# A change to a kernel

A Trainium2 kernel in Tile. Each change is traced through the code before it is run; then its result is given, and at the end why.

## The inputs

From the reference program:

~~~python
D_MODEL = 1024
BATCH = 1
SEQ = 512
DEPTH = 2
ATT_WIDTH = D_MODEL // 2
HEAD_DIM = 128
ATT_HEADS = ATT_WIDTH // HEAD_DIM
ROT_DIM = HEAD_DIM // 4
ROPE_THETA = 500000.0
MOBA_BLOCK = 256
MOBA_TOPK = 3
Q_CHUNK = 128
POOL_WIDTH = D_MODEL // 2
POOL_WINDOWS = (2, 4, 8, 16)
POOL_GROUPS = len(POOL_WINDOWS)
POOL_GROUP_W = POOL_WIDTH // POOL_GROUPS
EVEN_IN = 4 * ATT_WIDTH + 2 * POOL_WIDTH
S5_WIDTH = D_MODEL // 2
S5_GROUP_IN = 16
S5_GROUPS = S5_WIDTH // S5_GROUP_IN
S5_STATE = 64
CONV_WIDTH = D_MODEL // 2
CONV_K = 31
ODD_IN = 2 * S5_WIDTH + 3 * CONV_WIDTH
N_EVEN = (DEPTH + 1) // 2
N_ODD = DEPTH // 2
EPS = 1e-6
NEG = -1e30
kernel_name = "hybrid_moba_pool_s5_conformer"
~~~

The reference program's inputs, by name, type and shape:

~~~text
x: float32 [1, 512, 1024]
pre_norm_g: float32 [2, 1024]
post_norm_g: float32 [2, 1024]
e_w_in: float32 [1, 1024, 3072]
e_pool_w: float32 [1, 4, 128, 128]
e_pool_scale: float32 [1, 512]
e_w_out: float32 [1, 1024, 1024]
o_w_in: float32 [1, 1024, 2560]
o_lam_re: float32 [1, 32, 64]
o_lam_im: float32 [1, 32, 64]
o_log_dt: float32 [1, 32]
o_b_re: float32 [1, 32, 64, 16]
o_b_im: float32 [1, 32, 64, 16]
o_c_re: float32 [1, 32, 16, 64]
o_c_im: float32 [1, 32, 16, 64]
o_d: float32 [1, 512]
o_glu_w: float32 [1, 512, 1024]
o_glu_b: float32 [1, 1024]
o_dw: float32 [1, 31, 512]
o_ln_g: float32 [1, 512]
o_ln_b: float32 [1, 512]
o_pw: float32 [1, 512, 512]
o_w_out: float32 [1, 1024, 1024]
~~~

## The kernel

This version passes the check below. Parts that the changes do not touch are left out, as marked.

~~~python
from collections import defaultdict
from contextlib import ExitStack, nullcontext
import math
import numpy as _np
import concourse.bacc as bacc
import concourse.bass as bass
import concourse.tile as tile
from concourse import mybir
from concourse._compat import with_exitstack
from concourse.bass_utils import run_bass_kernel_spmd
from concourse.masks import make_identity
F32 = mybir.dt.float32
F32R = mybir.dt.float32r
BF16 = mybir.dt.bfloat16
I32 = mybir.dt.int32
AF = mybir.ActivationFunctionType
ALU = mybir.AluOpType
AX = mybir.AxisListType
PSUM = bass.MemoryType.PSUM
DRAM = bass.MemoryType.DRAM
MUL, ADD, SUB, MAX, MIN = ALU.mult, ALU.add, ALU.subtract, ALU.max, ALU.min
T, D = 512, 1024
EPS = 1e-6
Q = 4
NCH = T // Q
NG, NS, NI = 32, 64, 16
GC = 8
NSET = NG // GC
KC = 31
WARM = 3
RND = 12582912.0
@with_exitstack
def tile_hybrid_trunk(ctx, tc, A):
    nc = tc.nc
    x, out = A["x"], A["out"]
    V, S, G = nc.vector, nc.scalar, nc.gpsimd
    const = ctx.enter_context(tc.tile_pool(name="const", bufs=1))
    hp = ctx.enter_context(tc.tile_pool(name="hp", bufs=2))
    xv = ctx.enter_context(tc.tile_pool(name="xv", bufs=8))
    wp = ctx.enter_context(tc.tile_pool(name="wp", bufs=4))
    sm = ctx.enter_context(tc.tile_pool(name="sm", bufs=8))
    pz = ctx.enter_context(tc.tile_pool(name="pz", bufs=4, space=PSUM))
    pt = ctx.enter_context(tc.tile_pool(name="pt", bufs=2, space=PSUM))
    dr = ctx.enter_context(tc.tile_pool(name="dr", bufs=8, space=DRAM))
    def f(ap):
        return ap.bitcast(F32)
    def tt(e, o, a, b, op):
        return e.tensor_tensor(o, a, b, op=op)
    def stt(e, o, a, s, b, op0, op1):
        e.scalar_tensor_tensor(o, a, s, b, op0=op0, op1=op1)
    def ts(e, o, a, s1, s2, op0, op1=None):
        if op1 is None:
            e.tensor_scalar(o, a, s1, None, op0=op0)
        else:
            e.tensor_scalar(o, a, s1, s2, op0=op0, op1=op1)
    def tcol(t):
        return slice(t * 128, (t + 1) * 128)
# ... lines 58 to 61 left out
    def rsqrt(v, n=1, t=None, seed=None):
        y = sm.tile([128, n], F32, tag=f"rsy{n}", name="rsy")
        if t is None:
            t = sm.tile([128, n], F32, tag=f"rst{n}", name="rst")
# ... lines 66 to 74 left out
    def root(v, bias, n=1):
        q, w, r = (sm.tile([128, n], F32, tag=f"{a}{n}", name=a) for a in ("rq", "rw", "rr"))
        S.activation(q, v, AF.Sqrt, bias=bias)
        ts(V, w, v, bias, -0.5, ADD, MUL)
        V.reciprocal(r, q)
        if n == 1:
            ts(V, q, r, w, r, MUL, MUL)
            ts(V, r, q, 1.5, r, ADD, MUL)
        else:
            stt(V, q, r, w, r, MUL, MUL)
            stt(V, r, q, 1.5, r, ADD, MUL)
        return r
    def mm3(p, sh, sl, mh, ml, start, stop):
        nc.tensor.matmul(p, sh, mh, start=start, stop=False)
        nc.tensor.matmul(p, sh, ml, start=False, stop=False)
        return nc.tensor.matmul(p, sl, mh, start=False, stop=stop)
    def split(hi, lo, src, eng=None):
        i = S.activation(hi, src, AF.Copy)
        tt(eng or V, lo, src, f(hi), SUB)
        return i
# ... lines 95 to 97 left out
    def wp_block():
        hi = wp.tile([128, 2, 512], F32R, tag="whi", name="whi")
        lo = wp.tile([128, 2, 512], F32R, tag="wlo", name="wlo")
        return hi, lo
    def add_group(name, ap, kord, segs, eng, gain=None, alloc=wp_block, by_input=False, by_output=False, j0=0):
        for j, k2 in enumerate(kord):
            index[name, j0 + j] = len(order)
            order.append((ap, k2, segs, eng, gain, alloc, by_input, by_output))
    def load(upto, parts=((0, 2),)):
        while loaded[0] < min(upto, len(order)):
            ap, k2, segs, *_, by_output = order[loaded[0]]
            b = Block()
            b.raw = wp.tile([128, 2, 512], F32, tag="raw", name="raw", bufs=3)
# ... lines 111 to 131 left out
    def prefetch(upto):
        while emitted[0] < min(upto, len(order)):
# ... lines 134 to 138 left out
            if gain is None and not by_input and not isinstance(hi, list):
                with tc.issue_after(hold[i]) if i in hold else nullcontext():
                    S.activation(hi, b.raw, AF.Copy)
                tt(eng, lo, b.raw, f(hi), SUB)
            for h in range(2):
# ... lines 144 to 147 left out
                elif isinstance(hi, list):
                    with tc.issue_after(hold[i]) if i in hold else nullcontext():
                        S.activation(hi[h], b.raw[:, h], AF.Copy)
                    tt(eng, lo[h], b.raw[:, h], f(hi[h]), SUB)
# ... lines 152 to 160 left out
    def wblock(name, j, ahead=3):
        i = index[name, j]
        prefetch(i + 1 + ahead)
        return blocks[i]
    after, last_mm = defaultdict(list), [None]
    def run_after(*key):
        for fn in after.pop(key, []):
            fn()
    def zbanks():
        return [pz.tile([128, 512], F32, tag="z", name="z") for _ in range(4)]
    def proj_t(name, sh, sl):
        z = zbanks()
        for j in range(4):
            w = wblock(name, j)
            for t in range(4):
                for i in range(2):
                    k = j * 2 + i
                    last_mm[0] = mm3(z[t], sh[k][:, tcol(t)], sl[k][:, tcol(t)], w.h[i], w.l[i], k == 0, k == 7).ins
            run_after(name, j)
        return z
    def proj_c(name, sh, sl, nk=8):
        z = zbanks()
        for j in range(nk // 2):
            proj_cols(z, name, j, 3, sh, sl, slice(0, T), nk)
            run_after(name, j)
        return z
    def proj_cols(z, name, j, ahead, sh, sl, hc, nk=8, ms=range(4)):
        w = wblock(name, j, ahead)
        for m in ms:
            for i in range(2):
                k = j * 2 + i
                b = mm3(z[m][:, hc], w.h[i][:, tcol(m)], w.l[i][:, tcol(m)], sh[k][:, hc], sl[k][:, hc],
                        k == 0, k == nk - 1)
        last_mm[0] = b.ins
    warm = const.tile([128, 1], F32, name="warm")
    V.memset(warm, 0.0)
    S.activation(warm, warm, AF.Square)
    ident = const.tile([128, 128], F32, name="ident")
    make_identity(nc, ident)
    l0 = ExitStack()
    ps = l0.enter_context(tc.tile_pool(name="ps", bufs=2, space=PSUM))
    wk = l0.enter_context(tc.tile_pool(name="wk", bufs=2))
    qp = l0.enter_context(tc.tile_pool(name="qp", bufs=5))
    l0p = {"pk": l0.enter_context(tc.tile_pool(name="pk", bufs=1))}
    pstk = ExitStack()
    pe = pstk.enter_context(tc.tile_pool(name="pe", bufs=1))
    def big():
        return qp.tile([128, 4, 512], F32, tag="qk", name="qk")
    def bigr():
        return qp.tile([128, 4, 512], F32R, tag="qk", name="qk")
    xa, xb = big(), big()
    xs0 = [(xx[:, 2 * i], xx[:, 2 * i + 1]) for xx in (xa, xb) for i in range(2)]
    def load_x(xs, t, hs=(0, 1)):
        for h in hs:
            nc.sync.dma_start(xs[h], x[0, tcol(t), h * 512:(h + 1) * 512])
    gcol = const.tile([128, 8], F32, name="gcol")
    gn = pe.tile([8, 128], F32, name="gn")
# ... lines 218 to 226 left out
    add_group("o00", A["e_w_out"][0], OK0, [(0, 512)], G)
    add_group("o01", A["e_w_out"][0], OK0, [(512, 512)], G, alloc=lambda: alt.pop(0)())
    alt = []
    add_group("sa", w1, K8, [(0, 256), (1024, 128), (1536, 128)], G, by_input=True)
    add_group("sb", w1, K8, [(256, 256), (1152, 128), (1664, 128)], G, by_input=True)
    add_group("ab1", w1, K8, [(1280, 256), (1792, 256)], G)
    add_group("gd", w1, K8, [(2048, 512)], G)
    add_group("gc", w1, K8, [(512, 512)], G)
    add_group("gl0", A["o_glu_w"][0], K4, [(0, 256), (512, 256)], G, by_output=True)
# ... lines 236 to 249 left out
    lamn = pe.tile([32, 2, 2, 64], F32, name="lamn")
    for i, nm in ((0, "o_lam_re"), (1, "o_lam_im")):
        nc.sync.dma_start(lamn[:, i], A[nm][0].unsqueeze(1).to_broadcast([32, 2, 64]))
    ldt = pe.tile([128, NG], F32, name="ldt")
# ... lines 254 to 256 left out
    cs = wk.tile([128, 4, 2, 32], F32, name="cs", bufs=1)
    nc.sync.dma_start(cs, A["rope"].rearrange("(t p) s c -> p t s c", p=128))
    mask = wk.tile([128, 128], F32, name="mask", bufs=1)
    nc.sync.dma_start(mask, A["mask"])
    def sumsq(src, jpool):
        ss = sm.tile([128, 1], F32, tag="ss", name="ss")
        jk = jpool.tile([128, 512], BF16, tag="junk", name="junk", bufs=1)
        S.activation(jk[:, 0:src.shape[-1]], src, AF.Square, scale=1.0 / 32.0, accum_out=ss)
        return ss
    def new_hT():
        hh = [hp.tile([128, 4, T], F32R, tag="hh", name=f"hh{k}") for k in range(2)]
        hl = [hp.tile([128, 4, T], F32R, tag="hl", name=f"hl{k}") for k in range(2)]
        return hh, hl
    def by_k(tiles):
        return [t[:, i] for t in tiles for i in range(4)]
    def to_hT(src, q, t, hh, hl):
        p = pt.tile([128, 4, 128], F32, tag="t", name="tp")
        for i in range(4):
            nc.tensor.transpose(p[:, i], src[:, tcol(i)], ident)
        return split(hh[q][:, :, tcol(t)], hl[q][:, :, tcol(t)], p)
    def wt():
        return wk.tile([128, 512], F32, tag="t", name="wt", bufs=5)
    p = pt.tile([128, 4, 128], F32, tag="t", name="tp")
    for _ in range(WARM):
        nc.tensor.matmul(p[:, 0], ident, ident, start=True, stop=True)
    p = pt.tile([128, 8], F32, tag="t", name="tp")
# ... lines 283 to 286 left out
    ssq = sm.tile([128, 2, 4], F32, tag="ssq", name="ssq", bufs=1)
    def hT0(t, qs):
        for q in qs:
            i = to_hT(xs0[t][q], q, t, *h0)
        return i.ins
    def ss0(t):
        for q in range(2):
            jk = wk.tile([128, 512], BF16, tag="junk", name="junk", bufs=1)
            S.activation(jk, xs0[t][q], AF.Square, scale=1.0 / 32.0, accum_out=ssq[:, q, t:t + 1])
    s2 = const.tile([128, 1], F32, name="s2")
    V.memset(s2[0:64], 1.0)
    V.memset(s2[64:128], -1.0)
    U = const.tile([128, 9, 2, 16], F32, name="U")
    rho = const.tile([128, NG], F32, name="rho")
    Pd, Gd = [], []
    Kd = dr.tile([NI, NG // 2, 2, Q, NI], F32, tag="kd", name="kd", bufs=1)
    par = {}
    def psm(name, n=NG):
        return pe.tile([128, n], F32, tag=name, name=name)
    def tmp():
        return pe.tile([128, NG], F32, tag="tmp", name="tmp", bufs=8)
    def e2k(tag, bufs=1):
        return pe.tile([128, 512], F32, tag=tag, name=tag, bufs=bufs)
# ... lines 310 to 357 left out
    def cmul(e, orr, oi, ar, ai, br, bi, x1, x2):
        tt(e, x1, ai, bi, MUL)
        tt(e, x2, ar, bi, MUL)
        tt(e, orr, ar, br, MUL)
        tt(e, orr, orr, x1, SUB)
        tt(e, oi, ai, br, MUL)
        tt(e, oi, oi, x2, ADD)
    DR = (slice(32, 64), slice(96, 128))
    def s5_loads():
        b1 = pe.tile([128, NG, NI], F32, name="b1")
        b2 = pe.tile([128, NG, NI], F32, name="b2")
        with nc.allow_non_contiguous_dma(reason="state-major parameters"):
            for dst, lo, nm in ((b1, 0, "o_b_re"), (b1, 64, "o_b_im"), (b2, 0, "o_b_im"), (b2, 64, "o_b_re")):
                nc.sync.dma_start(dst[lo:lo + 64], A[nm][0].rearrange("g p i -> p g i"))
        par.update(b1=b1, b2=b2)
    def s5_loads2():
        cn = e2k("e1", 2).rearrange("p (m a b) -> p m a b", m=4, a=2)
        for i, nm in ((0, "o_c_re"), (1, "o_c_im")):
            nc.sync.dma_start(cn[:, :, i], A[nm][0].rearrange("(m g) c p -> (g c) m p", m=4))
        dm = pe.tile([128, NG // 2, 2 * NI], F32, name="dm")
        for r in DR:
            nc.sync.dma_start(dm[r].rearrange("p g c -> p (g c)"), A["o_d"][0:1, :].broadcast_to([32, 512]))
        par.update(cn=cn, dm=dm)
    lam = pe.tile([128, 2, NG], F32, name="lam")
    def s5_lam():
        p = pt.tile([128, 2, NG], F32, tag="t", name="tp")
        for i in range(2):
            nc.tensor.transpose(p[:, i], lamn[:, i].rearrange("p a b -> p (a b)"), ident[0:32, 0:32])
        S.activation(lam, p, AF.Copy)
    def s5_small():
# ... lines 388 to 394 left out
        AR = pe.tile([128, Q + 1, NG], F32, name="AR")
        AI = pe.tile([128, Q + 1, NG], F32, name="AI")
# ... lines 397 to 430 left out
    def s5_bc():
        AR, AI, fr, fi = (par[n] for n in ("AR", "AI", "fr", "fi"))
        ct1 = pe.tile([128, NG, NI], F32, name="ct1")
        ct2 = pe.tile([128, NG, NI], F32, name="ct2")
        p = pt.tile([128, 512], F32, tag="t", name="tp")
        with tc.issue_after(q_end[0]):
            for m in range(4):
                nc.tensor.transpose(p[:, tcol(m)], par["cn"][:, m].rearrange("p a b -> p (a b)"), ident)
# ... lines 439 to 444 left out
        IC = pe.tile([128, 8, 128 + 2 * NI], F32, name="IC")
        G.tensor_copy(IC[:, :, 0:128], ident.unsqueeze(1).to_broadcast([128, 8, 128]))
        kk = pe.tile([128, NG // 2, 2 * NI], F32, name="kk")
        b1, b2 = par["b1"], par["b2"]
        def bc(ap):
            return ap.unsqueeze(2).to_broadcast([128, NG, NI])
# ... lines 451 to 457 left out
        GR = pe.tile([128, Q, NG], F32, name="GR")
        GI = pe.tile([128, Q, NG], F32, name="GI")
# ... lines 460 to 463 left out
    def s5_phasors():
        for k in range(9):
            uc, us = U[:, k, 0], U[:, k, 1]
            a1, a2 = (const.tile([128, 16], F32, tag=n, name=n, bufs=1) for n in ("pa1", "pa2"))
            if k:
                cmul(G, uc, us, U[:, k - 1, 0], U[:, k - 1, 1], U[:, k - 1, 0], U[:, k - 1, 1], a1, a2)
            tt(G, a1, uc, uc, MUL)
            tt(G, a2, us, us, MUL)
            tt(G, a1, a1, a2, ADD)
            ts(G, a1, a1, -0.5, 1.5, MUL, ADD)
            tt(G, uc, uc, a1, MUL)
            tt(G, us, us, a1, MUL)
    ev_, last_rope, q_end = {}, [None], [None]
    def s5_set_e(c):
# ... lines 478 to 482 left out
        with tc.issue_after(last_rope[0]) if c > 1 else nullcontext():
# ... lines 484 to 488 left out
            g1, g2 = (pe.tile([128, GC, Q, NI], F32, tag=n, name=n, bufs=b) for n, b in (("g1", 2), ("g2", 1)))
# ... lines 490 to 495 left out
        Gd.append(dr.tile([128, 512], F32, tag="gd", name="gd"))
        nc.sync.dma_start(Gd[c].rearrange("p (g q) -> p g q", g=GC), g1.rearrange("p g q i -> p g (q i)"))
    def s5_set_p(c):
# ... lines 499 to 501 left out
        for h in (0, 2):
            p = (ps if h else pt).tile([128, 2, 128 + 2 * NI], F32, tag="s" if h else "t", name="tp")
            with tc.issue_after(last_mm[0]) if c < 2 else nullcontext():
                for i in range(2):
                    nc.tensor.matmul(p[:, i], ev[:, h + i], IC[:, c % 2 * 4 + h + i], start=True, stop=True)
            S.activation(pv[:, h:h + 2], p[:, :, 0:128], AF.Copy)
            S.activation(kk[:, c * 4 + h:c * 4 + h + 2], p[:, :, 128:], AF.Copy)
        Pd.append(dr.tile([128, 512], F32, tag="pd", name="pd"))
        nc.sync.dma_start(Pd[c], pin)
        if c == NSET - 1:
            with nc.allow_non_contiguous_dma(reason="lag kernels"):
                for g, r in enumerate(DR):
                    o = slice(g * NI, g * NI + NI)
# ... lines 515 to 518 left out
    def late_loads():
        with tc.issue_after(ld_ins[0].ins):
            s5_loads()
        load(index["k", 2] + 1)
        with tc.issue_after(ld_ins[0].ins):
            s5_loads2()
    after["q", 0] += [late_loads]
    after["q", 0] += [s5_small, s5_phasors]
    after["v", 1] += [lambda: root0_row()]
    after["k", 0] += [s5_bc, lambda: s5_set_e(0)]
    after["k", 1] += [lambda: s5_set_e(1)]
    for c, key in enumerate((("v", 0), ("v", 0), ("v", 1), ("v", 2))):
        after[key] += [lambda c=c: s5_set_p(c)] + ([lambda c=c: s5_set_e(c + 2)] if c + 2 < NSET else [])
    def rope_evac(z, t):
        zv = z.rearrange("p (h d) -> p h d", h=4)
        q = wt().rearrange("p (h d) -> p h d", h=4)
        r = wk.tile([128, 4, 32], F32, tag="r", name="r")
        cosb = csr[:, t, 0].unsqueeze(1).to_broadcast([128, 4, 32])
        sinb = csr[:, t, 1].unsqueeze(1).to_broadcast([128, 4, 32])
        S.activation(q[:, :, 32:128], zv[:, :, 32:128], AF.Copy, scale=rc0[0][:, t:t + 1])
        tt(V, r[:, :, 0:16], zv[:, :, 16:32], sinb[:, :, 0:16], MUL)
        tt(V, r[:, :, 16:32], zv[:, :, 0:16], sinb[:, :, 16:32], MUL)
        tt(V, zv[:, :, 0:32], zv[:, :, 0:32], cosb, MUL)
        last_rope[0] = tt(V, q[:, :, 0:32], zv[:, :, 0:32], r, ADD).ins
        return q
    rc0 = []
    csf = cs.rearrange("p t s c -> p t (s c)")
    csr = cs
    rbc = wk.tile([128, T], F32, name="rbc", bufs=1)
    def root0():
        v = sm.tile([128, 4], F32, tag="v0", name="v0", bufs=1)
        stt(V, v, ssq[:, 0], EPS, ssq[:, 1], ADD, ADD)
        rc0.append(rsqrt(v, 4))
        tt(V, csf, csf, rc0[0].unsqueeze(2).to_broadcast([128, 4, 64]), MUL)
    def root0_row():
        p = pt.tile([128, 4, 128], F32, tag="t", name="tp")
        for t in range(4):
            nc.tensor.transpose(p[:, t], rc0[0][:, t:t + 1].to_broadcast([128, 128]), ident)
        S.activation(rbc, p.rearrange("p t n -> p (t n)"), AF.Copy)
    def q_first():
# ... lines 559 to 562 left out
        for st in steps:
# ... lines 564 to 568 left out
            elif st[0] == "x":
                with tc.issue_after(split0[2]):
                    ss0(st[1])
            elif st[0] == "h":
# ... lines 573 to 575 left out
            else:
                t, j = st
                for i in range(2):
                    k = j * 2 + i
                    last_mm[0] = mm3(z[t], h0h[k][:, tcol(t)], h0l[k][:, tcol(t)], w[j].h[i], w[j].l[i], k == 0, k == 7).ins
        q_end[0] = last_mm[0]
        return z
    qk = []
    for name, nxt in (("q", "k"), ("k", "v")):
# ... lines 585 to 588 left out
        def tr(t, qs=qs, th=th, tl=tl):
            p = pt.tile([128, 4, 128], F32, tag="t", name="tp")
            for h in range(4):
                nc.tensor.transpose(p[:, h], qs[t][:, h], ident)
            split(th[:, :, tcol(t)], tl[:, :, tcol(t)], p)
        after[nxt, 0] = [lambda tr=tr: (tr(0), tr(1))] + after[nxt, 0]
        after[nxt, 1] = [lambda tr=tr: (tr(2), tr(3))] + after[nxt, 1]
    qh, ql, kh, kl = qk
    scale = 1.0 / math.sqrt(128.0)
    Pn, Pt, vh, vl = {}, {}, [], []
    def open_l0():
        pstk.close()
        for nm in ("ph", "cp", "pu"):
            l0p[nm] = l0.enter_context(tc.tile_pool(name=nm, bufs=1))
    ATT = ((("v", 1), 0, 0), (("v", 2), 1, 0), (("v", 2), 0, 1),
           (("pg0", 0), 2, 0), (("pg0", 1), 1, 1), (("pg0", 1), 0, 2), (("pg0", 2), 2, 1), (("pg0", 3), 1, 2), (("pg0", 3), 0, 3),
           (("pg1", 0), 2, 2), (("pg1", 1), 1, 3), (("pg1", 2), 2, 3))
    def att_scores(h):
        for qi in range(4):
            nk = (qi + 1) * 128
            s = ps.tile([128, 512], F32, tag="s", name="s")
            mm3(s[:, :nk], qh[:, h, tcol(qi)], ql[:, h, tcol(qi)], kh[:, h, :nk], kl[:, h, :nk], True, True)
            tt(V, s[:, tcol(qi)], s[:, tcol(qi)], mask, ADD)
            m, nm, su, rs = (sm.tile([128, 1], F32, tag=n, name=n) for n in ("m", "nm", "su", "rs"))
            V.tensor_reduce(m, s[:, :nk], axis=AX.X, op=MAX)
            ts(V, nm, m, -scale, None, MUL)
            P = l0p["pk"].tile([128, 512], F32, tag="P", name="P", bufs=4)
# ... lines 616 to 619 left out
    def att_trans(h):
        for k in range(4):
            p = pt.tile([128, 512], F32, tag="t", name="tp")
            for qi in range(k, 4):
                nc.tensor.transpose(p[:, tcol(qi)], Pn[h, qi][:, tcol(k)], ident)
            ph = l0p["ph"].tile([128, 512 - 128 * k], F32R, tag=f"ph{k}", name="ph")
            pl = l0p["ph"].tile([128, 512 - 128 * k], F32R, tag=f"pl{k}", name="pl")
            split(ph, pl, p[:, k * 128:])
            Pt[h, k] = (ph, pl)
    att = []
    def att_pv(h):
        if not att:
            att.append(big())
        o = ps.tile([128, 512], F32, tag="s", name="o")
        for k in range(4):
            ph, pl = Pt[h, k]
            mm3(o[:, k * 128:], vh[k][:, tcol(h)], vl[k][:, tcol(h)], ph, pl, k == 0, k == 3)
        S.activation(att[0][:, h], o, AF.Copy)
    Td, tabs = dr.tile([2, 128, 16 * NCH], F32, tag="td", name="td", bufs=1), []
    def s5_tables():
        xx = l0p["cp"].tile([128, 2, 256], F32, name="xx")
        for h in range(2):
            c, s = (l0p["cp"].tile([128, 1024], F32, tag="ch", name="tab", bufs=4).rearrange("p (g c) -> p g c", c=NCH)
# ... lines 643 to 654 left out
    def tab_store(h):
        with tc.issue_after(ld_ins[0].ins):
            for i, w in enumerate(tabs[h]):
                nc.sync.dma_start(Td[i, :, h * 1024:h * 1024 + 1024], w.rearrange("p g c -> p (g c)"))
    after["v", 3] += [s5_tables]
    after["pg0", 3] += [lambda: tab_store(0)]
    after["pg1", 1] += [lambda: tab_store(1)]
    after["v", 2] += [open_l0]
    for key, fn, h in ATT:
        after[key] += [lambda fn=fn, h=h: (att_scores, att_trans, att_pv)[fn](h)]
    z = proj_t("v", h0h, h0l)
    for t in range(4):
        a = xv.tile([128, 512], F32R, tag="v", name="vh")
        b = xv.tile([128, 512], F32R, tag="v", name="vl")
        S.activation(a, z[t], AF.Copy, scale=rc0[0][:, t:t + 1])
# ... lines 670 to 673 left out
    pscale = const.tile([128, 4], F32, name="pscale")
    pwt = wt()
    pwh = pu.tile([128, 4, 128], F32R, name="pwh")
    pwl = pu.tile([128, 4, 128], F32R, name="pwl")
    rcnt = wk.tile([128, 4, 16], F32, name="rcnt", bufs=1)
    with nc.allow_non_contiguous_dma(reason="per-channel scales"):
        nc.sync.dma_start(pscale, A["e_pool_scale"][0].rearrange("(g p) -> p g", p=128))
    pwt = pwt.rearrange("p (g d) -> p g d", g=4)
# ... lines 682 to 686 left out
    def pool_branch(g, zg, zu):
        sgb[g] = pu.tile([128, 16 + 512], F32, tag="u", name="sgb", bufs=5)[:, 0:512]
        tt(V, sgb[g], zg, rbc, MUL)
        S.activation(sgb[g], sgb[g], AF.Silu)
        w = 2 << g
        u = pu.tile([128, 16 + 512], F32, tag="u", name="u", bufs=5)
# ... lines 693 to 696 left out
        while step < w:
            b = pu.tile([128, 16 + 512], F32, tag="u", name="ub", bufs=5)
# ... lines 699 to 706 left out
        mh = cp.tile([128, 512], F32R, tag="mh", name="mh")
        ml = cp.tile([128, 512], F32R, tag="ml", name="ml")
        split(mh, ml, m)
        ms[g] = (mh, ml)
    def pool_mm(g):
        y = ps.tile([128, 512], F32, tag="s", name="y")
        mm3(y, pwh[:, g], pwl[:, g], ms[g][0], ms[g][1], True, True)
        yc = wt()
        stt(V, yc, y, pscale[:, g:g + 1], sgb[g], MUL, MUL)
        chl = cp.tile([128, 1024], F32R, tag="ch", name="chl", bufs=4)
        ch[4 + g], cl[4 + g] = chl[:, 0:512], chl[:, 512:]
        split(ch[4 + g], cl[4 + g], yc)
    for n, nxt in ((0, "pg1"), (1, "ga")):
        z = proj_c(f"pg{n}", h0h, h0l)
        for i in range(2):
            g = 2 * n + i
            if g < 3:
                after[nxt, i] = [lambda g=g: pool_mm(g)] + after[nxt, i]
            pool_branch(g, z[i], z[2 + i])
    vec = const.tile([128, 4, 2], F32, name="vec")
    gb = const.tile([128, 8], F32, name="gb")
    dw = const.tile([128, 4, KC + 1], F32, name="dw")
    def conv_loads():
        par["dwn"] = pk.tile([128, 512], F32, tag="P", name="dwn", bufs=4)[0:KC]
        nc.sync.dma_start(par["dwn"], A["o_dw"][0])
        with nc.allow_non_contiguous_dma(reason="per-channel scales"):
            nc.sync.dma_start(vec[:, :, 0], A["o_ln_g"][0].rearrange("(m p) -> p m", p=128))
            nc.sync.dma_start(vec[:, :, 1], A["o_ln_b"][0].rearrange("(m p) -> p m", p=128))
            nc.sync.dma_start(gb, A["o_glu_b"][0].rearrange("(m p) -> p m", p=128))
    def conv_params():
        p = pt.tile([128, 4, KC + 1], F32, tag="t", name="tp")
        for m in range(4):
            nc.tensor.transpose(p[:, m, 0:KC], par["dwn"][:, tcol(m)], ident[0:KC, 0:KC])
        S.activation(dw[:, :, 0:KC], p[:, :, 0:KC], AF.Copy)
    gpost, gpre1 = [], []
    def load_gains():
        for lst, src in ((gpost, A["post_norm_g"][0:1]), (gpre1, A["pre_norm_g"][1:2])):
            for h in range(2):
                t_ = pk.tile([128, 512], F32, tag="P", name="gain", bufs=4)
                nc.sync.dma_start(t_, src[:, h * 512:(h + 1) * 512].broadcast_to([128, 512]))
                lst.append(t_)
    after["ga", 0] += [conv_loads]
    after["ga", 2] += [conv_params]
    after["ga", 2] += [load_gains]
    z = proj_c("ga", h0h, h0l)
    cah, cal = bigr(), bigr()
    for g in range(4):
        tt(V, z[g], z[g], rbc, MUL)
        if g == 1:
            pool_mm(3)
        S.activation(z[g], z[g], AF.Silu)
    for g in range(4):
        tt(V, z[g], z[g], att[0][:, g], MUL)
        ch[g], cl[g] = cah[:, g], cal[:, g]
        gated = split(ch[g], cl[g], z[g]).ins
        if g == 1:
            hold[index["o00", 3]] = gated
    for j in range(4):
        hold[index["o01", j]] = gated
    def out_mm(z, names, c, t, ch, cl, kord, ahead):
        for j, k2 in enumerate(kord):
            w = wblock(names, j, ahead(j))
            for i in range(2):
                k = k2 * 2 + i
                mm3(z, ch[k][:, tcol(t)], cl[k][:, tcol(t)], w.h[i][:, c], w.l[i][:, c],
                    j == 0 and i == 0, j == 3 and i == 1)
    alt += [lambda: (lambda a: (a[:, 0:2], a[:, 2:4]))(bigr()) for _ in range(3)]
    alt.append(lambda: [[pu.tile([128, 528], F32R, tag="u", name="ow", bufs=5)[:, 0:512] for _ in range(2)] for _ in range(2)])
    xt = [[xv.tile([128, 512], F32, tag="v", name="xh") for _ in range(2)] for _ in range(4)]
    with tc.issue_after(ld_ins[0].ins):
        for t in range(4):
            load_x(xt[t], t)
    h1 = new_hT()
    hh, hl = by_k(h1[0]), by_k(h1[1])
    full = slice(0, 512)
    def next_hT(t, xn):
        for q in range(2):
            to_hT(xn[q], q, t, *h1)
    def root2(ss):
        se = sm.tile([128, 1], F32, tag="se", name="se")
        ts(V, se, ss[0], EPS, None, ADD)
        return root(ss[1], se)
    def add_norm(t, yg, ss):
        r = root2(ss)
        ss = []
        for q in range(2):
            stt(V, yg[q], yg[q], r, xt[t][q], MUL, ADD)
            ss.append(sumsq(yg[q], wk))
            S.activation(xt[t][q], yg[q], AF.Copy)
        r = root2(ss)
        if t == 3:
            S.activation(warm, r, AF.Sigmoid)
        xn = [wt(), wt()]
        for q in range(2):
            stt(V, xn[q], yg[q], r, gpre1[q], MUL, MUL)
        return xn
    xns, yg, ss = [], defaultdict(list), defaultdict(list)
    z2 = [ps.tile([128, 512], F32, tag="s", name="z") for _ in range(2)]
    for j, k2 in enumerate(OK0):
        w = wblock("o00", j)
        for t in range(2):
            for i in range(2):
                k = k2 * 2 + i
                mm3(z2[t], ch[k][:, tcol(t)], cl[k][:, tcol(t)], w.h[i], w.l[i], j + i == 0, j == 3 and i == 1)
    for t, q in ((0, 0), (1, 0), (0, 1), (1, 1), (2, 0), (2, 1), (3, 0), (3, 1)):
        if t < 2 and not q:
            z = z2[t]
        else:
            z = (ps if t == 3 else pz).tile([128, 512], F32, tag="s" if t == 3 else "z", name="z")
            out_mm(z, f"o0{q}", full, t, ch, cl, OK0, lambda j: 3 - j)
        ss[t].append(sumsq(z, wk))
        yg[t].append(z)
        tt(V, z, z, gpost[q], MUL)
        if (t, q) == (3, 0):
            prefetch(index["sa", 0] + 4)
        if q:
            if t:
                next_hT(t - 1, xns[t - 1])
            xns.append(add_norm(t, yg[t], ss[t]))
    zb = zbanks()
    z_sa = zb[2:] + zb[:2]
    for j in range(4):
        proj_cols(z_sa, "sa", j, 3 - j, hh, hl, slice(0, 256))
        if j == 1:
            next_hT(3, xns[3])
    l0.close()
    l1 = ExitStack()
    l1s = ExitStack()
    pa = l1.enter_context(tc.tile_pool(name="pa", bufs=1, space=PSUM))
    ps = l1.enter_context(tc.tile_pool(name="ps1", bufs=1, space=PSUM))
    kp = l1.enter_context(tc.tile_pool(name="kp", bufs=4))
    sp = l1s.enter_context(tc.tile_pool(name="sp", bufs=1))
    sc = l1s.enter_context(tc.tile_pool(name="sc", bufs=2))
    def lt():
        return kp.tile([128, 512], F32, tag="lt", name="lt", bufs=4)
    ones = kp.tile([128, 128], F32, name="ones", bufs=1)
    V.memset(ones, 1.0 / 512.0)
    tb = sp.tile([128, NG // 2, 128], F32, name="tb")
    def toeplitz():
        G.memset(tb, 0.0)
        for g in range(2):
            for j in range(Q):
                i0 = (g * Q + j) * NI
                nc.sync.dma_start(tb[i0:i0 + NI, :, i0:g * 64 + 64], Kd[:, :, g, 0:Q - j].rearrange("i r q o -> i r (q o)"))
    sets, Ut, yb, yT = {}, {}, {}, [None] * 4
    def s5_load(m):
        p = sc.tile([128, 4, 128], F32, tag="p", name="pin", bufs=1)
        g = sc.tile([128, 8, 64], F32, tag="g", name="gout", bufs=1)
        nc.sync.dma_start(p.rearrange("p r n -> p (r n)"), Pd[m])
        nc.sync.dma_start(g.rearrange("p g n -> p (g n)"), Gd[m])
        rot = []
        for d in range(2):
            w = sc.tile([128, 8, NCH], F32, tag=f"rot{d}", name="rot", bufs=2)
            for h in range(2):
                nc.sync.dma_start(w[h * 64:h * 64 + 64].rearrange("p g c -> p (g c)"),
                                  Td[d, m // 2 * 64:m // 2 * 64 + 64, m % 2 * 8 * NCH:(m % 2 + 1) * 8 * NCH])
            rot.append(w)
        sets[m] = [p, g, None, rot]
    def su_turn(m, z):
        us = kp.tile([128, Q, NCH], F32, tag="yl", name="us")
        S.activation(us, z.rearrange("p (c j) -> p j c", j=Q), AF.Copy)
        ud = dr.tile([Q, 128, NCH], F32, tag="ud", name="ud", bufs=4)
        nc.sync.dma_start(ud.rearrange("j p c -> p j c"), us)
        Ut[m] = kp.tile([128, 4, NCH], F32, tag="yh", name="ug")
        for g in range(2):
            nc.sync.dma_start(Ut[m][g * 64:g * 64 + 64], ud.rearrange("j (i r g) c -> g (j i) r c", r=4, g=2)[g])
    def s5_state(m):
        sets[m][2] = []
        both = [pt.tile([128, 4, NCH], F32, tag="t", name="s") for _ in range(2)]
        for i in range(4):
            for h in range(2):
                hf = slice(h * 64, h * 64 + 64)
                nc.tensor.matmul(both[h][:, i], sets[m][0][hf, i], Ut[m][hf, i], start=True, stop=True)
        for h in range(2):
            rc, rs = (w.rearrange("p (r g) c -> p g r c", g=2)[:, h] for w in sets[m][3])
            s = both[h]
            sh = [128, 4, NCH]
            rd = sc.tile(sh, F32, tag="rd", name="rd", bufs=2)
            g0 = m * 8 + h
            S.activation(rd[:, :, 1:], rho[:, g0:g0 + 7:2].unsqueeze(2).to_broadcast([128, 4, NCH - 1]), AF.Copy)
            G.memset(rd[:, :, 0:1], 0.0)
            sw = sc.tile(sh, F32, tag="sw", name="sw", bufs=3)
            S.activation(sw[0:64], s[64:128], AF.Copy)
            S.activation(sw[64:128], s[0:64], AF.Copy, scale=-1.0)
            tt(G, sw, sw, rs, MUL)
            tt(V, s, s, rc, MUL)
            tt(V, s, s, sw, ADD)
            V.tensor_tensor_scan(s.rearrange("p r c -> p (r c)"), rd.rearrange("p r c -> p (r c)"),
                                 s.rearrange("p r c -> p (r c)"), 0.0, op0=MUL, op1=ADD)
            rw = sc.tile(sh, F32, tag="sw", name="rw", bufs=3)
            S.activation(rw[0:64], s[64:128], AF.Copy)
            S.activation(rw[64:128], s[0:64], AF.Copy, scale=-1.0)
            xf = sc.tile(sh, F32, tag="xf", name="xf", bufs=3)
            G.memset(xf[:, :, 0:1], 0.0)
            tt(G, rw, rw, rs, MUL)
            tt(V, s, s, rc, MUL)
            n = NCH - 1
            tt(V, xf[:, :, 1:], s[:, :, 0:n], rw[:, :, 0:n], SUB)
            sets[m][2].append(xf)
    def s5_out(m):
        _, gt, xf, _ = sets[m]
        y = ps.tile([128, 4, NCH], F32, tag="s", name="y")
        first = nc.tensor.matmul(y[:, 0], tb[:, m * 4], Ut[m][:, 0], start=True, stop=False).ins
        with tc.issue_after(first):
            for r in range(1, 4):
                nc.tensor.matmul(y[:, r], tb[:, m * 4 + r], Ut[m][:, r], start=False, stop=False)
        for r in range(4):
            for i in range(2):
                g = r * 2 + i
                nc.tensor.matmul(y[i * 64:i * 64 + 64, r], gt[:, g], xf[i][:, r], start=False, stop=r == 3)
        ysb = sc.tile([128, 4, NCH], F32, tag="ysb", name="ysb", bufs=1)
        S.activation(ysb, y, AF.Copy)
        yd = dr.tile([Q, NI, 4, 2, NCH], F32, tag="yd", name="yd", bufs=4)
        for g in range(2):
            nc.sync.dma_start(yd.rearrange("q i r g c -> g (q i) r c")[g], ysb[g * 64:g * 64 + 64])
        yb[m] = sc.tile([128, Q, NCH], F32, tag="yb", name="yb", bufs=1)
        nc.sync.dma_start(yb[m], yd.rearrange("q i r g c -> (i r g) q c"))
    def s5_yT(m):
        a = kp.tile([128, NCH, Q], F32R, tag="yh", name="yh")
        b = kp.tile([128, NCH, Q], F32R, tag="yl", name="yl")
        split(a, b, yb[m].rearrange("p q c -> p c q"), G)
        yT[m] = (a.rearrange("p c q -> p (c q)"), b.rearrange("p c q -> p (c q)"))
    gp, ca, ln = [None] * 4, [None] * 4, {}
    def conv_in(m, za, zb):
        g = kp.tile([128, 30 + T], F32, tag="gp", name="gp", bufs=4)
        G.memset(g[:, 0:30], 0.0)
        S.activation(g[:, 30:], zb, AF.Sigmoid)
        tt(V, g[:, 30:], za, g[:, 30:], MUL)
        gp[m] = g
    NP = (6, 4, 4, 12)
    taps = [(m, k) for m in range(4) for k in range(KC - NP[m])]
    ptaps = [(m, k) for m in range(4) for k in range(KC - NP[m], KC)]
    acc, pacc = {}, {}
    def ptap():
        m, k = ptaps.pop(0)
        src, c = gp[m][:, k:k + T], dw[:, m, k:k + 1]
        if m not in pacc:
            pacc[m] = kp.tile([128, T], F32, tag="pacc", name="pacc", bufs=2)
            S.activation(pacc[m], src, AF.Copy, scale=c)
        else:
            u = lt()
            S.activation(u, src, AF.Copy, scale=c)
            tt(G, pacc[m], pacc[m], u, ADD)
    def conv(n, n_p=3):
        for _ in range(n_p):
            if ptaps and gp[ptaps[0][0]] is not None:
                ptap()
        for _ in range(min(n, len(taps))):
            m, k = taps[0]
            if gp[m] is None:
                return
            taps.pop(0)
            src, c = gp[m][:, k:k + T], dw[:, m, k:k + 1]
            if k == 0:
                acc[m] = pa.tile([128, T], F32, tag="acc", name="acc")
                ts(V, acc[m], src, c, None, MUL)
                continue
            stt(V, acc[m], src, c, acc[m], MUL, ADD)
            if k == KC - NP[m] - 1:
                while any(i == m for i, _ in ptaps):
                    ptap()
                ca[m] = kp.tile([128, T], F32, tag="ca", name="ca", bufs=4)
                tt(V, ca[m], acc[m], pacc[m], ADD)
    def ln_mean():
        s = lt()
        tt(G, s, ca[0], ca[1], ADD)
        tt(G, s, s, ca[2], ADD)
        mu = ps.tile([128, 512], F32, tag="s", name="mu")
        nc.tensor.matmul(mu, ones, s, start=True, stop=False)
        ln["mu"] = nc.tensor.matmul(mu, ones, ca[3], start=False, stop=True).ins
        for m in range(4):
            tt(V, ca[m], ca[m], mu, SUB)
        def sq(m):
            q = lt()
            S.activation(q, ca[m], AF.Square)
            return q
        a, b, c, ln["q"] = (sq(m) for m in range(4))
        tt(V, a, a, b, ADD)
        tt(V, a, a, c, ADD)
        ln["s"] = a
    def ln_var():
        v = ps.tile([128, 4, 3], F32, tag="s", name="var")
        for t in range(4):
            nc.tensor.matmul(v[:, t, 0:1], ln["s"][:, tcol(t)], ones[:, 0:1], start=True, stop=False)
            ln["var"] = nc.tensor.matmul(v[:, t, 0:1], ln["q"][:, tcol(t)], ones[:, 0:1], start=False, stop=True).ins
        vv = sm.tile([128, 4], F32, tag="vv", name="vv")
        ts(V, vv, v[:, :, 0], EPS, None, ADD)
        ts(V, v[:, :, 1], v[:, :, 0], EPS, None, ADD)
        ln["r"] = rsqrt(v[:, :, 1], 4, v[:, :, 2], vv)
    def ln_out():
        rb = pt.tile([128, 4, 128], F32, tag="t", name="rb")
        for t in range(4):
            ln["rb"] = nc.tensor.transpose(rb[:, t], ln["r"][:, t:t + 1].to_broadcast([128, 128]), ident).ins
        for m in range(4):
            tt(V, ca[m], ca[m], rb.rearrange("p t n -> p (t n)"), MUL)
    after["sa", 0] += [toeplitz]
    for n in ("sb", "ab1", "gd", "gc"):
        for j in range(4):
            after[n, j] += [lambda: conv(8)]
    after["sa", 1] += [lambda: s5_load(0)]
    def s5_step(fn, m, key, ahead):
        def run():
            with tc.issue_after(last_mm[0]), tc.high_priority(ahead):
                fn(m)
        after[key] = [run] + after[key]
    for m, (a, b) in enumerate(zip((('sb', 1), ('sb', 2), ('ab1', 1), ('ab1', 2)), (('ab1', 1), ('ab1', 3), ('gd', 2), ('gc', 0)))):
        if m < 3:
            after[a] = [lambda m=m: s5_load(m + 1)] + after[a]
        s5_step(s5_state, m, a, 300)
        s5_step(s5_yT, m, b, 0)
        s5_step(s5_out, m, b, 0)
    for j in range(4):
        proj_cols(z_sa, "sa", j, 3 - j, hh, hl, slice(256, 512), ms=(2, 3))
    conv_in(0, *z_sa[2:])
    for j in range(4):
        proj_cols(z_sa, "sa", j, 3, hh, hl, slice(256, 512), ms=(0, 1))
        run_after("sa", j)
    for m in range(2):
        su_turn(m, z_sa[m])
    z = proj_c("sb", hh, hl)
    for m in range(2):
        su_turn(2 + m, z[m])
    conv_in(1, *z[2:])
    z = proj_c("ab1", hh, hl)
    for i in range(2):
        conv_in(2 + i, z[i], z[2 + i])
    z = proj_c("gd", hh, hl)
    sgd = []
    for m in range(4):
        sgd.append(kp.tile([128, 512], F32, tag="sgd", name="sgd"))
        S.activation(sgd[m], z[m], AF.Silu)
    after["gc", 1] += [lambda: conv(len(taps))]
    after["gc", 2] += [ln_mean]
    after["gc", 3] += [ln_var]
    z = proj_c("gc", hh, hl)
    sgc = hp.tile([128, 4, T], F32, tag="hh", name="sgc")
    for m in range(4):
        S.activation(sgc[:, m], z[m], AF.Silu)
    l1s.close()
    cv = l1.enter_context(tc.tile_pool(name="cv", bufs=2))
    gain = cv.tile([128, D], F32, name="gain", bufs=1)
    nc.sync.dma_start(gain, A["post_norm_g"][1:2, :].broadcast_to([128, D]))
    def ct():
        return cv.tile([128, 512], F32, tag="t", name="ct", bufs=6)
    ch, cl, sn = [], [], []
    def pw_bank(m):
        pool, tag = ((ps, "s"), (pt, "t"), (pa, "acc"), (pt, "t"))[m]
        return pool.tile([128, 512], F32, tag=tag, name="z")
    def ln_silu():
        for m in range(4):
            a = pw_bank(m)
            S.activation(a, ca[m], AF.Silu, scale=vec[:, m, 0:1], bias=vec[:, m, 1:2])
            nh = cv.tile([128, 512], F32R, tag="nh", name="nh", bufs=4)
            nl = cv.tile([128, 512], F32R, tag="nl", name="nl", bufs=4)
            split(nh, nl, a)
            sn.append((nh, nl))
    c1 = (hp.tile([128, 4, T], F32R, tag="hh", name="c1h"), hp.tile([128, 4, T], F32R, tag="hl", name="c1l"))
    yh, yl = [a for a, _ in yT], [b for _, b in yT]
    for n in range(2):
        z = zbanks()
        proj_cols(z, f"gl{n}", 0, 3, yh, yl, slice(0, T), 4)
        if n:
            ln_out()
        with tc.issue_after(ln["var"]) if n else nullcontext():
            proj_cols(z, f"gl{n}", 1, 3, yh, yl, slice(0, T), 4, (2, 3))
        with tc.issue_after(ln["mu"]):
            proj_cols(z, f"gl{n}", 1, 3, yh, yl, slice(0, T), 4, (0, 1))
        for i in range(2):
            m = 2 * n + i
            s = ct()
            S.activation(s, z[2 + i], AF.Sigmoid, bias=gb[:, 4 + m:5 + m])
            a = ct()
            stt(V, z[i], z[i], gb[:, m:m + 1], s, ADD, MUL)
            tt(V, a, z[i], sgc[:, m], MUL)
            split(c1[0][:, m], c1[1][:, m], a)
    ln_silu()
    c2 = (hp.tile([128, 4, T], F32R, tag="hh", name="c2h"), hp.tile([128, 4, T], F32R, tag="hl", name="c2l"))
    ch, cl = by_k((c1[0], c2[0])), by_k((c1[1], c2[1]))
    zo = zbanks()
    def o10(js):
        for j in js:
            w = wblock("o10", j)
            for t in range(4):
                for i in range(2):
                    k = j * 2 + i
                    mm3(zo[t], ch[k][:, tcol(t)], cl[k][:, tcol(t)], w.h[i], w.l[i], k == 0, k == 7)
    with tc.issue_after(ln["rb"]):
        o10((0, 1))
    for m in range(4):
        z = pw_bank(m)
        for j in range(2):
            w = wblock("pw", j)
            for i in range(2):
                k = j * 2 + i
                mm3(z, w.h[i][:, tcol(m)], w.l[i][:, tcol(m)], sn[k][0], sn[k][1], k == 0, k == 3)
        a = ct()
        tt(V, a, z, sgd[m], MUL)
        split(c2[0][:, m], c2[1][:, m], a)
    o10((2, 3))
    z = zo
    s0, yg0 = [], []
    for t in range(4):
        s0.append(sumsq(z[t], cv))
        yg0.append(cv.tile([128, 512], F32, tag="y0", name="y0", bufs=4))
        tt(V, yg0[t], z[t], gain[:, 0:512], MUL)
    for t in range(4):
        yg1 = ct()
        se = sm.tile([128, 1], F32, tag="se", name="se")
        ts(V, se, s0[t], EPS, None, ADD)
        cols = (slice(0, 256), slice(256, 512)) if t == 3 else (full,)
        for c in cols:
            z = pz.tile([128, 512], F32, tag="z", name="z")
            out_mm(z[:, c], "o11", c, t, ch, cl, OK1, lambda j: 3 - j)
            s1 = sumsq(z[:, c], cv)
            if c is cols[-1]:
                r = root(s1, se)
            else:
                tt(V, se, se, s1, ADD)
            tt(V, yg1[:, c], z[:, c], gain[:, 512:1024][:, c], MUL)
        for q, yg in ((0, yg0[t]), (1, yg1)):
            for c in (full,):
                stt(V, xt[t][q][:, c], yg[:, c], r, xt[t][q][:, c], MUL, ADD)
                nc.sync.dma_start(out[0, tcol(t), q * 512:(q + 1) * 512][:, c], xt[t][q][:, c])
    l1.close()
_INS = ("x", "pre_norm_g", "post_norm_g", "e_w_in", "e_pool_w", "e_pool_scale", "e_w_out",
        "o_w_in", "o_lam_re", "o_lam_im", "o_log_dt", "o_b_re", "o_b_im", "o_c_re", "o_c_im", "o_d",
        "o_glu_w", "o_glu_b", "o_dw", "o_ln_g", "o_ln_b", "o_pw", "o_w_out")
def _constants():
    pos = _np.arange(T, dtype=_np.float64)
    ang = pos[:, None] * _np.power(500000.0, -_np.arange(0, 32, 2) / 32.0)[None, :]
    c, s = _np.cos(ang), _np.sin(ang)
    rope = _np.stack([_np.concatenate([c, c], 1), _np.concatenate([-s, s], 1)], 1).astype(_np.float32)
    i = _np.arange(128)
    mask = _np.where(i[None, :] <= i[:, None], 0.0, -1e30).astype(_np.float32)
    rcnt = _np.stack([1.0 / _np.minimum(_np.arange(16) + 1, w) for w in (2, 4, 8, 16)]).astype(_np.float32)
    return {"rope": rope, "mask": mask, "rcnt": rcnt}
def kernel(**inputs):
    arrays = {n: _np.ascontiguousarray(_np.asarray(inputs[n])) for n in _INS}
    arrays.update(_constants())
    nc = bacc.Bacc("TRN2", target_bir_lowering=False, num_devices=1)
    aps = {n: nc.dram_tensor(n, a.shape, mybir.dt.from_np(a.dtype), kind="ExternalInput").ap()
           for n, a in arrays.items()}
    aps["out"] = nc.dram_tensor("out", (1, T, D), F32, kind="ExternalOutput").ap()
    with tile.TileContext(nc, schedule_with_timeline_sim=True) as tc:
        tile_hybrid_trunk(tc, aps)
    res = run_bass_kernel_spmd(nc, [arrays], core_ids=[0])
    return _np.asarray(res.results[0]["out"])
~~~

## The check

Each version is built for the chip and then run in the instruction-level simulator with its race detector on. The run must end, and the outputs must be finite and agree with the reference within bounds. A version can fail by a data race, a semaphore race, a deadlock, NaN or inf, wrong values, a read of memory that it has not written, or a refusal by the build. The simulator fills memory that was never written with NaN and refuses most reads of bytes that still belong to an earlier tile. Tile gives a tile its slot at its first write; tiles of one tag take their slots in the order in which the code first writes them, while other ready work may be reordered; a deadlock over slots is found when the kernel is built.

## Change 1, to the kernel above

~~~diff
--- before.py
+++ after.py
@@ -930,9 +930,10 @@
     def conv_in(m, za, zb):
         g = kp.tile([128, 30 + T], F32, tag="gp", name="gp", bufs=4)
         G.memset(g[:, 0:30], 0.0)
-        S.activation(g[:, 30:], zb, AF.Sigmoid)
+        gate = S.activation(g[:, 30:], zb, AF.Sigmoid).ins
         tt(V, g[:, 30:], za, g[:, 30:], MUL)
         gp[m] = g
+        return gate
     NP = (6, 4, 4, 12)
     taps = [(m, k) for m in range(4) for k in range(KC - NP[m])]
     ptaps = [(m, k) for m in range(4) for k in range(KC - NP[m], KC)]
@@ -1013,7 +1014,8 @@
         if m < 3:
             after[a] = [lambda m=m: s5_load(m + 1)] + after[a]
         s5_step(s5_state, m, a, 300)
-        s5_step(s5_yT, m, b, 0)
+        if m > 1:
+            s5_step(s5_yT, m, b, 0)
         s5_step(s5_out, m, b, 0)
     for j in range(4):
         proj_cols(z_sa, "sa", j, 3 - j, hh, hl, slice(256, 512), ms=(2, 3))
@@ -1028,13 +1030,16 @@
         su_turn(2 + m, z[m])
     conv_in(1, *z[2:])
     z = proj_c("ab1", hh, hl)
-    for i in range(2):
-        conv_in(2 + i, z[i], z[2 + i])
+    gates = [conv_in(2 + i, z[i], z[2 + i]) for i in range(2)]
+    with tc.issue_after(gates[1]):
+        s5_yT(0)
     z = proj_c("gd", hh, hl)
     sgd = []
     for m in range(4):
         sgd.append(kp.tile([128, 512], F32, tag="sgd", name="sgd"))
-        S.activation(sgd[m], z[m], AF.Silu)
+        gate = S.activation(sgd[m], z[m], AF.Silu).ins
+    with tc.issue_after(gate):
+        s5_yT(1)
     after["gc", 1] += [lambda: conv(len(taps))]
     after["gc", 2] += [ln_mean]
     after["gc", 3] += [ln_var]
~~~

### Trace

1. The diff, hunk by hunk.
- Hunk 1: `conv_in` keeps the Sigmoid instruction as `gate` and returns it. No buffer changes.
- Hunk 2: the hooks `s5_step(s5_yT, m, b, 0)` remain only for m = 2, 3. This touches `yb` (pool `sc`, tag "yb", bufs=1) and tags "yh", "yl" of `kp` (pool default bufs=4).
- Hunk 3: `s5_yT(0)` is called after `proj_c("ab1")` and both `conv_in`, behind `gates[1]`. `s5_yT(1)` is called after `proj_c("gd")` and the four Silu, behind the last Silu.

2. Hunk 1 and the names. `.ins` is taken from an activation, as `split(...).ins` does for `gated`. Operands are unchanged. `yb[0]` is set in `s5_out(0)` at key ("ab1", 1), `yb[1]` in `s5_out(1)` at ("ab1", 3); both run inside `proj_c("ab1")`, before the new calls. `yT[0..3]` are first used after `l1s.close()`, by which point all four are set. No name is missing.

3. Program order. `s5_step` prepends, so at one key `s5_out` runs before `s5_yT`. The keys b are ("ab1",1), ("ab1",3), ("gd",2), ("gc",0).
- Before: out0, yT0, out1, yT1, out2, yT2, out3, yT3.
- After: out0, out1, conv_in(2), conv_in(3), yT0, out2, yT2, Silu of `sgd`, yT1, out3, yT3.
`s5_yT(2)` at ("gd",2) now stands ahead of `s5_yT(1)` in the code.

4. Tag "yb", one slot, first trips. The lines are `yb[m] = sc.tile([128, Q, NCH], F32, tag="yb", name="yb", bufs=1)` and `nc.sync.dma_start(yb[m], yd.rearrange(...))`. The only readers are in `split(a, b, yb[m].rearrange("p q c -> p c q"), G)`: a ScalarE Copy into `a`, then a GpSimd SUB into `b`. The DMA into `yb[1]` is written before `s5_yT(0)`, so it waits for the slot until both readers of `yb[0]` finish. Can they finish without `yb[1]`? The Copy waits on `gates[1]`, the Sigmoid of `z[3]` of "ab1", which needs the ab1 matmuls of j = 3. Those precede `s5_out(1)` in the code and need no `yb`. It also needs slots for `a` and `b`, taken up in step 6. This first inversion can resolve, with the `yb[1]` DMA merely late.

5. Tag "yb", middle trips. First writes of the tag go `yb[0]`, `yb[1]`, `yb[2]`, `yb[3]`. With one slot, `yb[2]` is filled only after `yb[1]` is released, which is after the Copy and the SUB of `s5_yT(1)`. So `s5_yT(2)`, which reads `yb[2]`, can start only after `s5_yT(1)` has completed.

6. Tags "yh" and "yl". Tiles of "yh" are `Ut[0..3]` from `su_turn`, then the `a` of each `s5_yT`; tiles of "yl" are `us` 0..3, then each `b`. In code order the first writes of "yh" are now Ut0, Ut1, Ut2, Ut3, a0, a2, a1, a3, and of "yl" us0..us3, b0, b2, b1, b3.
Are slots short? `Ut[m]` is last read by the matmuls of `s5_out(m)`. a0 takes the slot of Ut0 after out0. After out1 and out2 two more slots are free, enough for a2 and a1. The `us` tiles are released once their DMA to `ud` is done. The count of slots is sufficient; the question is the order.

7. The order within the tag. Tiles of one tag are first written in the order in which the code writes them. The first write of a2 is `S.activation(hi, src, AF.Copy)` in `s5_yT(2)`, and the code writes it before the same line in `s5_yT(1)`. The chain is then:
- Copy into a1 comes after Copy into a2 (tag "yh" order).
- Copy into a2 reads `yb[2]`, so it waits on the DMA into `yb[2]`.
- That DMA waits for the single "yb" slot, held by `yb[1]`.
- `yb[1]` is released only after Copy into a1 and SUB into b1 have read it.
The chain returns to its start. The same ring exists through "yl": b1 follows b2, the SUB into b2 reads `yb[2]`, and the SUB into b1 is a reader that `yb[1]` needs. A free slot does not break the ring, since a1 may not be written ahead of a2. `tc.high_priority(0)` on `s5_yT(2)` changes priority and removes none of these four edges. The ring holds on every schedule.

8. The `issue_after(gate)` edge. The Copy into a1 also waits on the Silu of `z[3]` of "gd", which needs the gd matmuls of j = 3. In the code these follow `s5_out(2)`. The matmuls of out2 need `xf`, `gt`, `tb`, Ut2 and the `ps1` bank, freed by `S.activation(ysb, y, AF.Copy)` of out1. `ysb` (bufs=1) of out1 is released after its two DMAs to `yd`, which do not depend on `yb`. So the Silu can run; this edge delays a1 but is not needed for the cycle of step 7.

9. What hangs behind the ring. `yb[3]` follows `yb[2]`, a3 follows a1, and the `gl0` projection reads all four `yT` pairs through `yh, yl`. The pool `cv` opens after `l1s.close()`, with `yb` tiles of `sc` never released. No output DMA can be reached.

10. Remaining places. Could stale bytes be read? `yb[0]` and `yb[1]` are separate tile objects kept in the dict, and each keeps its slot until its readers finish, so a late read still sees its own data. `yd` has bufs=4 for four uses. Engines and dtypes of `split(..., G)` are the same SBUF operands as before: no PSUM operand reaches GpSimd. No tile is added, so space is unchanged. The removed hooks take with them only `issue_after(last_mm[0])` and a priority, both ordering hints; data waits come from the tile accesses. `load` and `prefetch` are partly left out and play no part in the ring.

11. Weighing. Names, operands, space and data reads close without a fault, and the inversion of out1 and yT0 resolves. The inversion of yT2 and yT1 does not: the write order of "yh" and "yl" puts set 2 first, while the single slot of "yb" puts set 1 first. This is certain rather than schedule-dependent and is met while slots are assigned, before any value is computed. The forecast is a deadlock over slots, found when the kernel is built.

Verdict before the run: it deadlocks (chance of passing: 6 in 100).

### Result

The version deadlocked.

~~~text
DeadlockException: Deadlock detected!
Tile yb_3919 (needed by I-3920, InstDMACopy from kernel.py::923) is waiting for a slot of tag 'yb' (without tag= or offset=, a tile's tag is its name) of pool 'sc' (bufs=1); all of that tag's slots are held by yb_3755.
Tile whi_4283 (needed by I-4285, InstActivation from kernel.py::141) is waiting for a slot of tag 'whi' (without tag= or offset=, a tile's tag is its name) of pool 'wp' (bufs=4); all of that tag's slots are held by whi_4085, whi_4129, whi_4182, whi_4253.
Tile z_4327 (needed by I-4337, InstMatmult from kernel.py::88) is waiting for a slot of tag 'z' (without tag= or offset=, a tile's tag is its name) of pool 'pz' (bufs=4); all of that tag's slots are held by z_4249, z_4250, z_4251, z_4252.
Tile raw_4335 (needed by I-4336, InstDMACopy from kernel.py::122) is waiting for a slot of tag 'raw' (without tag= or offset=, a tile's tag is its name) of pool 'wp' (bufs=3); all of that tag's slots are held by raw_4186, raw_4257, raw_4287.
If the tiles on a line above must be live at the same time, raise bufs= for their tag or give some of them another tag.
  line 1155, in kernel: with tile.TileContext(nc, schedule_with_timeline_sim=True) as tc:
~~~

## Trying a fix

Step 7 found this fault: likely `yb_3755` is set 1's tile and `yb_3919` set 2's, wanted by `I-3920`. The `whi`, `z` and `raw` lines likely are stalled followers. `s5_yT(2)` must follow `s5_yT(1)` in the code; moving it needs no further `yb` slot.

~~~diff
--- before.py
+++ after.py
@@ -1015,5 +1015,5 @@
             after[a] = [lambda m=m: s5_load(m + 1)] + after[a]
         s5_step(s5_state, m, a, 300)
-        if m > 1:
+        if m > 2:
             s5_step(s5_yT, m, b, 0)
         s5_step(s5_out, m, b, 0)
@@ -1041,4 +1041,5 @@
     with tc.issue_after(gate):
         s5_yT(1)
+        s5_yT(2)
     after["gc", 1] += [lambda: conv(len(taps))]
     after["gc", 2] += [ln_mean]
~~~

The order of splits becomes 0, 1, 2, 3 in "yh", "yl" and "yb" alike, and `s5_yT(3)` stays after `s5_out(3)`. The Silu that gates set 1 needs no `yb[2]`, so the slot is released. Each of the four "yh" splits follows a freed `Ut` tile, and space is unchanged. The remaining risk is a wait in left-out weight code or a hidden ring between the later splits and "gd"; both look unlikely. Chance of passing: 88 in 100.

The patched version passed the check.

The run confirms that one code order for the splits and the "yb" tiles ends the deadlock; the patched version was not run on a chip. The patch cures the fault for the check and keeps `s5_yT(0)` and `s5_yT(1)` where the change put them. It gives up the early place of `s5_yT(2)` at ("gd", 2), so set 2's split now waits for the last "gd" Silu. The "must" in the try holds only while "yb" has one slot: a second slot would remove the wait of `yb[2]` for `yb[1]` and so open the ring too, if the pool has room; that was not run.

## Why change 1 failed

The check's rule, not a skill page, decides the case: tiles of one tag are first written in code order, and a tile gets its slot only at that write.

In the original kernel `bufs=1` was safe for "yb" because each `s5_yT(m)` directly followed `s5_out(m)`. The order of the splits and the order of the "yb" tiles therefore agreed.

On a chip. The build stops while the instructions are being ordered, so no program exists and nothing reaches a chip.

The trace in hindsight. Step 7 decided it, joining the single "yb" slot of step 5 with the "yh" write order of step 6; these three hold. The message does not print the tag-order edge, which rests on the check's stated rule. It lists no "yh" or "yl" slot wait, which agrees with step 6's count. The patched version keeps `s5_yT(0)` after `s5_out(1)` behind `gates[1]` and passes, which bears out step 4: that inversion resolves. Step 9's remark on `cv` opening after `l1s.close()` leaned on builder behaviour that the message does not show. No deciding step used left-out lines.

To carry over. When a consumer of a `bufs=1` tile is moved later, check whether it now stands after the consumer of the next tile of that tag. If both consumers write tiles of one shared tag, the write order and the slot order form a cycle even with free slots.
